# A change to a kernel

A Trainium2 kernel in raw Bass. Each change is traced through the code before it is run; then its result is given, and at the end why.

## The inputs

From the reference program:

~~~python
D_MODEL = 1024
BATCH = 1
SEQ = 1024
DEPTH = 2
DEC_BATCH = 1
DEC_SEQ = 32
PAST_LEN = 1024
CHUNK = 64
Q_BLOCK = 128
HEAD_DIM = 64
FOX_HEADS = 6
FOX_W = FOX_HEADS * HEAD_DIM
SWA_HEADS = 6
SWA_KV_HEADS = 2
SWA_GROUP = SWA_HEADS // SWA_KV_HEADS
SWA_W = SWA_HEADS * HEAD_DIM
SWA_KV_W = SWA_KV_HEADS * HEAD_DIM
WINDOW = 128
WINDOW_CHUNKS = WINDOW // CHUNK
MLA_HEADS = 4
MLA_Q_LORA = 256
MLA_KV_LORA = 128
MLA_NOPE = 64
MLA_ROPE = 32
MLA_V = 64
MLA_QK = MLA_NOPE + MLA_ROPE
MLA_W = MLA_HEADS * MLA_V
ROPE_BASE = 10000.0
MIX_W = FOX_W + SWA_W + MLA_W
D_FF = 2816
CONV_W = 3
EPS = 1e-6
NEG_INF = -1e30
IN_SIZES = (FOX_W, FOX_W, FOX_W, FOX_HEADS, SWA_W, SWA_KV_W, SWA_KV_W, MLA_Q_LORA, MLA_KV_LORA, MLA_ROPE)
IN_W = sum(IN_SIZES)
IN_CUTS = tuple(int(c) for c in np.cumsum(IN_SIZES)[:-1])
kernel_name = 'hybrid_fox_swa_mla_convffn_stream_step'
~~~

The reference program's inputs, by name, type and shape:

~~~text
x_prompt: float32 [1, 1024, 1024]
x_sample: float32 [1, 32, 1024]
cache_fox_k: float32 [2, 1, 1024, 6, 64]
cache_fox_v: float32 [2, 1, 1024, 6, 64]
cache_fox_logf: float32 [2, 1, 1024, 6]
cache_swa_k: float32 [2, 1, 128, 2, 64]
cache_swa_v: float32 [2, 1, 128, 2, 64]
cache_mla_ckv: float32 [2, 1, 1024, 128]
cache_mla_krope: float32 [2, 1, 1024, 32]
state_ffn_conv: float32 [2, 1, 2, 2816]
g_norm1: float32 [2, 1024]
w_in: float32 [2, 1024, 2214]
b_fox_f: float32 [2, 6]
g_fox_q: float32 [2, 64]
g_fox_k: float32 [2, 64]
g_swa_q: float32 [2, 64]
g_swa_k: float32 [2, 64]
swa_sinks: float32 [2, 6]
g_mla_cq: float32 [2, 256]
g_mla_ckv: float32 [2, 128]
w_mla_uq: float32 [2, 256, 384]
w_mla_ukv: float32 [2, 128, 512]
g_mla_q: float32 [2, 96]
g_mla_k: float32 [2, 96]
g_mix_out: float32 [2, 1024]
w_out: float32 [2, 1024, 1024]
g_norm2: float32 [2, 1024]
w_ffn_up: float32 [2, 1024, 5632]
w_ffn_conv: float32 [2, 3, 2816]
b_ffn_conv: float32 [2, 2816]
w_ffn_down: float32 [2, 2816, 1024]
~~~

## The kernel

This version passes the check below. Parts that the changes do not touch are left out, as marked.

~~~python
import itertools
import math
from contextlib import ExitStack, contextmanager
import numpy as np
import concourse.bass as bass
from concourse import mybir
F32 = mybir.dt.float32
F32R = mybir.dt.float32r
ACT = mybir.ActivationFunctionType
ALU = mybir.AluOpType
AX = mybir.AxisListType.X
P = 128
# ... lines 13 to 17 left out
TOK = SEQ + DEC
DC = D // P
QT = SEQ // P
# ... lines 21 to 23 left out
HD = 64
FOXH, SWAH, SWAKV, MLAH = 6, 6, 2, 4
# ... lines 26 to 47 left out
    def __init__(self, eng, sem, base=0):
        self.eng, self.sem, self.base, self.n = eng, sem, base, 0
# ... lines 50 to 59 left out
def bcast(ap, shape, *axes):
    for a in axes:
        ap = ap.unsqueeze(a)
    return ap.broadcast_to(shape)
C_ID, C_TRI, C_ONE, C_MFOX, C_MMLA, C_COS = 0, 128, 256, 384, 512, 640
# ... lines 65 to 71 left out
def const_table():
# ... lines 73 to 80 left out
    inv = (np.float32(10000.0) ** (-np.arange(half, dtype=np.float32) / np.float32(half))).astype(np.float32)
# ... lines 82 to 104 left out
class Places:
# ... lines 106 to 114 left out
    XT, Y = LO, LO
    END = LO + 33792
    ROW_OF_PROJ = 4 * IN_W
# ... lines 118 to 130 left out
class Rows:
    def __init__(self, k, lay):
        self.k, self.lay = k, lay
        sem = k.sems["vec"]
        self.rows_in, self.scaled = sem["r"], sem["d"]
# ... lines 136 to 138 left out
    def load(self, sp):
        k, lay = self.k, self.lay
        for at, src in self.free:
            sp.dma_start(k.row[:, at:at + src.shape[1]], src[lay].partition_broadcast(P)).then_inc(self.rows_in, 16)
    def scale(self, dve):
        row = self.k.row
# ... lines 145 to 147 left out
        last.then_inc(self.scaled, 1)
        dve.wait_ge(self.scaled, 1)
        mq = row[:, R_MQ:R_MQ + MQK]
        dve.tensor_tensor(mq, mq, row[:, R_MK:R_MK + MQK], ALU.mult).then_inc(self.scaled, 1)
class Load:
    def __init__(self, nc, k, places, bank):
        self.k, self.bank = k, bank
        sem = k.sems["tok"]
# ... lines 156 to 159 left out
        row = places.ROW_OF_PROJ
# ... lines 161 to 188 left out
    def turn_vectors(self, pe, l):
        ident = self.k.const[:, C_ID:C_ID + P]
# ... lines 191 to 195 left out
        pe.transpose(self.bank[:, 7, (2 * l + 1) * P:(2 * l + 1) * P + self.rest], self.vst[0:self.rest, 2 * l + 1, :],
                     ident[0:self.rest, 0:self.rest]).then_inc(self.vec_turned, 1)
    def turn(self, pe, t):
        n, ident = self.rows(t), self.k.const[:, C_ID:C_ID + P]
# ... lines 200 to 216 left out
    def scalar(self, act, t):
# ... lines 218 to 220 left out
        act.activation(self.hi[:, :, at], self.gx[:, :, at], ACT.Copy).then_inc(self.hi_done, 1)
# ... lines 222 to 243 left out
    def vector_root(self, dve, t):
        k = self.k
        dve.wait_ge(self.rooted, t + 1)
        dve.reciprocal(k.rs1[:, t:t + 1], k.rs1[:, t:t + 1]).then_inc(self.inverted, 1)
# ... lines 248 to 255 left out
    def scale_ready(self, act, t):
        act.wait_ge(self.inverted, t + 1)
        act.wait_ge(self.tile_moved[t], 32)
class MixedNorm:
    GROUPS, EARLY = 2, 6
# ... lines 261 to 269 left out
        sem = k.sems["mix"]
# ... lines 271 to 317 left out
    def scalar(self, act, n):
        if 0 <= n < self.PIECES:
            c, at = self.piece(n)
            act.wait_ge(self.normed, self.pieces0 + n + 1)
            act.activation(self.hi[:, c, at], self.y[:, c, at], ACT.Copy).then_inc(self.hi_done, 1)
    lowered = 0
    def pool_upto(self, pool, upto):
        for n in range(self.lowered, min(upto, self.PIECES)):
            c, at = self.piece(n)
            pool.wait_ge(self.hi_done, self.pieces0 + n + 1)
            if n:
                pool.wait_ge(self.lo_done, self.pieces0 + n)
            pool.tensor_tensor(self.lo[:, c, at], self.y[:, c, at], self.hi[:, c, at].bitcast(F32), ALU.subtract)\
                .then_inc(self.lo_done, 1)
            self.lowered = n + 1
            if n < QT:
                v, inverse = self.keys
                pool.wait_ge(self.lo_done, self.pieces0 + n + 1)
                pool.tensor_tensor(v[:, n], v[:, n], bcast(inverse[:, n, :], [P, MLAH, MQK], 2), ALU.mult)\
                    .then_inc(self.keys_done, 1)
                pool.wait_ge(self.keys_done, QT * self.lay + n + 1)
    def last_pieces(self):
        return [(n, t, self.EARLY + c) for n, (t, c) in enumerate(itertools.product(range(NT), range(2)))]
    def last_scalar(self, act, bank):
# ... lines 342 to 351 left out
        for n, t, c in self.last_pieces():
            act.wait_ge(self.normed, self.last0 + n + 1)
            act.activation(self.hi[:, c, self.cols(t)], self.y[:, c, self.cols(t)], ACT.Copy).then_inc(self.hi_done, 1)
# ... lines 355 to 390 left out
class ProjectIn:
# ... lines 392 to 394 left out
        self.k, self.lay, self.bank, self.proj, self.beside, self.rows = k, lay, bank, proj, beside, rows
        S = places.SLOT
# ... lines 397 to 400 left out
        sem = k.sems["win"]
# ... lines 402 to 405 left out
    def steps(self, eng, body, first=0):
# ... lines 407 to 432 left out
    def split(self, act, step):
        i, b = divmod(step, 2)
        act.wait_ge(self.raw_in[b], 16 * i + 16)
        act.activation(self.whi[b][:, :, :], self.raw[b][:, :, :], ACT.Copy).then_inc(self.hi_done[b], 1)
# ... lines 437 to 462 left out
        k, per, NB, bank = self.k, self.per, self.NB, self.bank
# ... lines 464 to 490 left out
        self.ld = load
# ... lines 492 to 508 left out
def first_layer_in(nc, k, places, proj, prep):
    with nc.psum_tensor("bank_a", [P, 8, 512], F32) as bank:
        prep.use(bank[:, 3:5, :])
        rows, ld = Rows(k, 0), Load(nc, k, places, bank)
        pin = ProjectIn(nc, k, 0, places, bank, proj, prep, rows)
        front = FrontOfFirst(ld)
        with nc.Block() as block:
            @block.sync
            def _(sp):
                sp.dma_start(k.const[:, :], k.consts).then_inc(ld.const_in, 16)
# ... lines 519 to 539 left out
            def _(dve):
# ... lines 541 to 546 left out
                dve.wait_ge(ld.lo_done, TT)
                pin.vector_samples(dve)
                rows.scale(dve)
                dve.wait_ge(ld.tile_moved[QT], 32)
# ... lines 551 to 557 left out
class FrontOfNext:
# ... lines 559 to 562 left out
    def __init__(self, k, bank, tail, ffn):
        self.k, self.bank, self.tail, self.ffn = k, bank, tail, ffn
        sem = k.sems["next"]
        self.summed, self.rooted, self.inverted = sem["sum"], sem["rt"], sem["iv"]
# ... lines 567 to 576 left out
    def scalar_tile(self, act, t):
# ... lines 578 to 585 left out
        act.wait_ge(self.inverted, 1)
    def vector(self, dve):
# ... lines 588 to 590 left out
        dve.reciprocal(k.rs1[0:DEC, QT:TT], k.rs1[0:DEC, QT:TT]).then_inc(self.inverted, 1)
class Prepare:
# ... lines 593 to 601 left out
    def __init__(self, nc, k, lay, places, proj):
        self.k, self.lay, self.proj = k, lay, proj
        small = [places.SMALL]
        def T(n, shape):
            at = small[0]
            small[0] = at + 4 * math.prod(shape[1:])
            assert small[0] <= places.LOW
            return places.at(f"{n}_{lay}", shape, at)
# ... lines 610 to 616 left out
        sem = k.sems["fox"]
        self.cached, self.stored, self.act_steps, self.dve_steps = (sem[n] for n in ("cl", "st", "act", "dve"))
# ... lines 619 to 623 left out
    def load_store(self, sp, columns_ready):
# ... lines 625 to 634 left out
        sp.wait_ge(self.dve_steps, self.LATENTS)
# ... lines 636 to 640 left out
        sp.wait_ge(self.dve_steps, self.LOGF)
        out(k.fox_logf_p[lay, 0].rearrange("(t p) h -> p t h", p=P), lf[:, 0:QT])
        out(k.fox_logf_s[lay, 0], lf[0:DEC, QT])
        sp.wait_ge(self.dve_steps, self.FOX_K)
# ... lines 645 to 648 left out
    def scalar_latents(self, act):
        own = Steps(act, self.act_steps)
        eps = self.k.const[:, C_EPS:C_EPS + 1]
        act.wait_ge(self.dve_steps, self.LAT_SUMS)
# ... lines 653 to 655 left out
    def scalar_fox(self, act):
        x, ax, e, u, r, lf = (self.g[:, n] for n in range(6))
        own = Steps(act, self.act_steps, 3)
        act.wait_ge(self.dve_steps, self.FOX_SUMS)
        own.after(act.activation(e, ax, ACT.Exp, scale=-1.0))
        act.wait_ge(self.dve_steps, self.ONE_PLUS)
# ... lines 662 to 665 left out
    def vector(self, dve, columns_ready):
# ... lines 667 to 693 left out
        for n, (v, w, row) in enumerate(((self.cq, QLORA, R_CQ), (self.ckv, KVLORA, R_CKV))):
# ... lines 695 to 726 left out
        for at, row in ((FOXH, R_FK), (0, R_FQ)):
            v = self.fox[:, :, at:at + FOXH]
            own.after(dve.tensor_tensor(v, v, bcast(self.ssf[:, :, at:at + FOXH], [P, TT, FOXH, HD], 3), ALU.mult))
            own.after(dve.tensor_tensor(v, v, bcast(k.row[:, row:row + HD], [P, TT, FOXH, HD], 1, 1), ALU.mult))
        assert own.n == self.FOX_Q
class SwaHeads:
    NH = SWAH + SWAKV
    SCALED = 3 * TT
    def __init__(self, nc, k, lay, s, proj):
        self.k, self.lay, self.proj = k, lay, proj
        self.sq = s.enter_context(nc.sbuf_tensor("ssq" + k.tag, [P, 2, self.NH, HD], F32))
        self.ss = s.enter_context(nc.sbuf_tensor("sss" + k.tag, [P, TT, self.NH], F32))
        self.heads = proj[:, :, O_SQ:O_SV].rearrange("p t (h d) -> p t h d", d=HD)
        sem = k.sems["swa"]
        self.pool_steps, self.summed, self.inverse_steps, self.stored = (sem[n] for n in ("p", "sum", "inv", "st"))
        self.squared = self.scaled = False
# ... lines 743 to 749 left out
    def pool_upto(self, pool, upto):
        own = Steps(pool, self.pool_steps)
        if upto >= 8 and not self.squared:
            self.squared = True
            for t in range(TT):
                if t >= 2:
                    pool.wait_ge(self.summed, t - 1)
                own.after(pool.tensor_tensor(self.sq[:, t % 2], self.heads[:, t], self.heads[:, t], ALU.mult))
        if upto >= 20 and not self.scaled:
            self.scaled = True
            own = Steps(pool, self.pool_steps, TT)
            pool.wait_ge(self.inverse_steps, 2)
            row = lambda at, n: bcast(self.k.row[:, at:at + HD], [P, n, HD], 1)
            for t in range(TT):
                v = self.heads[:, t]
                own.after(pool.tensor_tensor(v, v, bcast(self.ss[:, t], [P, self.NH, HD], 2), ALU.mult))
                own.after(pool.tensor_tensor(v[:, 0:SWAH], v[:, 0:SWAH], row(R_SQ, SWAH), ALU.mult))
                own.after(pool.tensor_tensor(v[:, SWAH:], v[:, SWAH:], row(R_SK, SWAKV), ALU.mult))
# ... lines 768 to 772 left out
    def scalar(self, act, n):
        if n == 9:
            own = Steps(act, self.inverse_steps)
            act.wait_ge(self.summed, TT)
            own.after(act.activation(self.ss[:, :, :], self.ss[:, :, :], ACT.Ln, scale=1.0 / HD,
                                     bias=self.k.const[:, C_EPS:C_EPS + 1]))
            own.after(act.activation(self.ss[:, :, :], self.ss[:, :, :], ACT.Exp, scale=-0.5))
def fox_rows(nc, k, prep, frow):
    with ExitStack() as s:
        ps = s.enter_context(nc.psum_tensor("fps" + k.tag, [P, 2, 512], F32))
        psF = s.enter_context(nc.psum_tensor("fpsF" + k.tag, [P, QT, P], F32))
        sem = k.sems["fox"]
# ... lines 785 to 787 left out
        with nc.Block() as block:
# ... lines 789 to 802 left out
            def _(act):
                act.wait_ge(f_turned, 1)
                act.activation(frow[0][:, :], psF[0:FOXH, :, :].rearrange("p t n -> p (t n)"), ACT.Copy,
# ... lines 806 to 815 left out
def attend_prompt(nc, k, kind, heads, kdim, q_of, k_of, v_of, kv_of, yT, yc, frow=None, alibi=None, beside=None, also=None,
                  gain=None):
    swa, fox, mla = (kind == n for n in ("swa", "fox", "mla"))
    pairs = heads // 2
    R = pairs * QT
    AHEAD, RQ = 3, 4
    def first(i):
        return max(i - 1, 0) if swa else 0
    units = []
    for r in range(R):
        i = r % QT
        if i + 1 - first(i) <= 4:
            units.append((r, (0, 1), True))
        else:
# ... lines 830 to 836 stand in the diff
        kT = [T("kT" + n, [96, 2, 2, SEQ], F32R) for n in ("hi", "lo")]
        NPR = 3
        pr = T("pr", [P, NPR, 2, 512])
# ... lines 840 to 845 stand in the diff
        psX = s.enter_context(nc.psum_tensor("psX" + kind + k.tag, [P, 2, 2, P], F32))
# ... lines 847 to 854 stand in the diff
            return (i + 1 - first(i)) * P
        shared = [(j, width(r)) for j, (r, es, _) in enumerate(units) if len(es) == 2]
        def shared_to(j):
            return sum(1 for n, _ in shared if n <= j)
        def next_tile(m):
            if 1 <= m <= NU and units[m - 1][2] and units[m - 1][0] + AHEAD < R:
                return units[m - 1][0] + AHEAD
        def units_to(r):
            return sum(1 for u in units if u[0] <= r)
        with nc.Block() as block:
            @block.sync
            def _(sp):
                if swa:
                    sp.dma_start(bias[:, :, :], alibi).then_inc(loaded, 16)
                if fox:
                    for p in range(pairs):
# ... lines 871 to 874 left out
                        for n in range(2):
                            if p == 0:
                                sp.wait_ge((cleared, dve_cleared)[n], 1)
# ... lines 878 to 882 left out
                    also(sp)
            @block.gpsimd
            def _(pool):
                if kdim < 96:
                    jobs = [(kT[0][64:96, 0], 0.0), (qT[0][64:96], 0.0)] + [(qT[0][64:65], 1.0)] * fox + \
                           [(kT[0][64:96, 1], 0.0), (kT[1][64:96, 1], 0.0)]
# ... lines 889 to 895 stand in the diff
                    pool.wait_ge(inverted, n + 1)
                    if n:
# ... lines 898 to 904 stand in the diff
            def _(pe):
                def turn_tile(r):
                    p, i = divmod(r, QT)
                    if r:
                        pe.wait_ge(x_lo, r)
                    for e in range(2):
                        h = 2 * p + e
                        pe.transpose(psX[0:kdim, 0, e, :], q_of(h)[:, i, :], ident)
                        last = pe.transpose(psX[0:kdim, 1, e, :], k_of(kv_of(h))[:, i, :], ident)
# ... lines 914 to 920 stand in the diff
                        pe.wait_ge(x_lo, r + 1)
                        if kdim < 96 and m == 0:
                            pe.wait_ge(cleared, 2 + fox)
                            pe.wait_ge(dve_cleared, 2)
                        if kdim < 96 and r == QT:
                            pe.wait_ge(cleared, 4 + fox)
                        if fox:
                            pe.wait_ge(row_in[p % 2], 64 * (p // 2 + 1))
                        if m >= 2:
                            pe.wait_ge(expd, m - 1)
                        f, w = first(i) * P, width(r)
                        for e in es:
                            both = len(es) == 2
                            for a in range(0, w, 512):
# ... lines 935 to 937 left out
                                for j, (x, y) in enumerate(((0, 0), (0, 1), (1, 0))):
# ... lines 939 to 942 left out
                                    last = pe.matmul(bank[:, n - P:n], k.identr[:, :],
                                                     (k.mfoxr if fox else k.mmlar)[:, :], start=False, stop=True)
                        last.then_inc(scored, 1)
                    if next_tile(m):
                        turn_tile(next_tile(m))
                    j = m - 2
# ... lines 949 to 955 stand in the diff
                        if j:
                            pe.wait_ge(t_low, j)
                            pe.wait_ge(t_high, j)
                        for n, e in enumerate(es):
                            flat = pr[:, j % NPR, n, :] if len(es) == 2 else \
                                pr[:, j % NPR].rearrange("p e n -> p (e n)")
                            for b in range(nb):
                                last = pe.transpose(psT[:, 4 * n + b, :], flat[:, b * P:(b + 1) * P], ident)
                        last.then_inc(turned, 1)
                    j = m - 3
                    if 0 <= j < NU and units[j][2]:
                        r = units[j][0]
# ... lines 968 to 982 stand in the diff
                    p, i = divmod(r, QT)
                    act.wait_ge(x_done, r + 1)
                    act.activation(qT[0][0:kdim, r % RQ, :, :], psX[0:kdim, 0], ACT.Copy, scale=gain if mla else 1.0)
                    act.activation(kT[0][0:kdim, p % 2, :, i * P:(i + 1) * P], psX[0:kdim, 1], ACT.Copy)\
# ... lines 987 to 993 stand in the diff
                    if 0 <= j < NU:
                        r, es, _ = units[j]
                        nb = min(4, width(r) // P)
                        act.wait_ge(turned, j + 1)
                        if r >= 2:
                            act.wait_ge(mixed, r - 1)
                        act.activation(pT[:, r % 2, es[0], 0:nb, :], psT[:, 0:nb, :], ACT.Copy).then_inc(t_low, 1)
                    if m < NU:
                        r, es, _ = units[m]
                        w = width(r) + sink
# ... lines 1004 to 1006 left out
                        for n, e in enumerate(es):
                            src, dst = psS[:, m % 2], pr[:, m % NPR]
                            if len(es) == 2:
                                src, dst = src[:, n, :], dst[:, n, :]
                            else:
                                src, dst = (v.rearrange("p e n -> p (e n)") for v in (src, dst))
# ... lines 1013 to 1024 stand in the diff
            def _(dve):
                own = Steps(dve, dve_steps)
                def low_part(r):
                    p, i = divmod(r, QT)
                    dve.wait_ge(x_hi, r + 1)
                    hi = qT[0][0:kdim, r % RQ, :, :].bitcast(F32)
                    if mla:
# ... lines 1032 to 1036 left out
                    dve.tensor_tensor(kT[1][0:kdim, p % 2, :, at], psX[0:kdim, 1],
                                      kT[0][0:kdim, p % 2, :, at].bitcast(F32), ALU.subtract).then_inc(x_lo, 1)
                if kdim < 96:
                    dve.memset(kT[1][64:96, 0].bitcast(F32), 0.0).then_inc(dve_cleared, 1)
                    dve.memset(qT[1][64:96].bitcast(F32), 0.0).then_inc(dve_cleared, 1)
                for r in range(AHEAD):
# ... lines 1043 to 1049 stand in the diff
                        ne = len(es)
                        dve.wait_ge(scored, m + 1)
                        if swa:
                            v = psS[:, m % 2, :, 0:w]
                            dve.tensor_tensor(v, v, bias[:, h:h + 2, 2 * P - w:2 * P], ALU.add)
                            own.after(dve.tensor_copy(psS[:, m % 2, :, w], k.row[:, R_SINK + h:R_SINK + h + 2]))
                        v = psS[:, m % 2, :, 0:w + sink] if ne == 2 else \
                            psS[:, m % 2].rearrange("p e n -> p (e n)")[:, 0:w]
                        dve.tensor_reduce(nmax[:, m, 0:ne], v, AX, ALU.max, negate=True).then_inc(maxed, 1)
                    j = m - 1
                    if 0 <= j < NU:
# ... lines 1061 to 1068 stand in the diff
                            v = pr[:, j % NPR].rearrange("p e n -> p (e n)")[:, 0:w]
                            dve.tensor_scalar(v, v, rtot[:, j, 0:1], None, ALU.mult).then_inc(normed, 1)
                    j = m - 2
                    if 0 <= j < NU:
                        r, es, _ = units[j]
                        nb = width(r) // P
                        dve.wait_ge(turned, j + 1)
                        if r >= 2:
                            dve.wait_ge(mixed, r - 1)
                        if len(es) == 2:
                            dve.tensor_copy(pT[:, r % 2, 1, 0:nb, :], psT[:, 4:4 + nb, :]).then_inc(t_high, 1)
                        else:
# ... lines 1081 to 1086 stand in the diff
    RB = 928
    def __init__(self, k, lay, proj):
        self.k, self.lay = k, lay
        past = lambda a, w: proj[:, 0:QT, a:a + w]
        self.kc, self.vc = past(0, FOXH * HD), past(FOXH * HD, FOXH * HD)
        self.ckc, self.krc = past(768, KVLORA), past(896, ROPE)
        sem = k.sems["cache"]
# ... lines 1094 to 1103 left out
class SampleHeads:
    PAIRS, GROUPS = 3, 2
    ROWS = [P, P // 2]
# ... lines 1107 to 1110 left out
    OLD = WIN - CHUNK
    zeros = 7
    def __init__(self, nc, k, lay, places, proj, yT, fs, caches, sem, stack, psS, psT, psO, psQ,
                 queries_out):
        self.k, self.lay, self.proj, self.yT, self.fs, self.caches = k, lay, proj, yT, fs, caches
        self.psS, self.psT, self.psO, self.psQ, self.queries_out = psS, psT, psO, psQ, queries_out
        (self.zeroed, self.q_turned, self.q_done, self.turned, self.act_out, self.dve_out, self.swa_in, self.y_done,
         self.dve_steps) = (sem[n] for n in ("z", "qt", "qd", "t", "ta", "td", "in", "y", "d"))
        self.scored, self.maxed, self.expd, self.normed, self.mixed = (sem[n] for n in ("s", "m", "e", "n", "o"))
        tag = k.tag
        T = lambda n, shape: stack.enter_context(nc.sbuf_tensor(n + tag, shape, F32))
        hole = lambda n, shape, t, col: places.in_proj(n + tag, shape, t, col)
        self.kT = T("fkT", [P, self.PAIRS, PAST + DEC])
        self.pr = [T("fpr", [P, PAST + DEC]), self.kT[:, 0, :]]
        self.rb, self.rb_new = proj[0:64, 0:QT, caches.RB:caches.RB + P], hole("frb", [64, DEC], 4, 1760)
        self.lb, self.fq = hole("flb", [64, 2 * P], 1, 1440), hole("ffq", [64, DEC], 2, 1760)
        self.pT, self.pT_new = proj[:, 0:QT, 0:2 * P], hole("fpT", [P, 2 * P], 3, 1440)
# ... lines 1128 to 1130 left out
        self.spT = [hole("spT", [P, P], 7, 1632), T("spTn", [P, P]), T("spT1", [P, 64]), T("spTn1", [P, 64])]
        self.st, self.sink = hole("sst", [P, 4, 2, 2], 5, 1760), hole("ssink", [P, 2], 5, 1776)
    def row_of(self, swa, h):
        return HD * (h // (SWAH // SWAKV)) if swa else HD * (h % 2)
# ... lines 1135 to 1140 left out
    def zero(self, pool):
        jobs = ((self.qz[0][:, :, :], 0.0), (self.qz[1][:, :, :], 0.0), (self.rb[0:32], 0.0), (self.rb[32:64], 1.0),
                (self.rb_new[0:32, :], 0.0), (self.rb_new[32:64, :], 1.0), (self.fq[32:64, :], 0.0))
        for n, (v, value) in enumerate(jobs):
# ... lines 1145 to 1147 left out
    def turn_queries(self, pe):
        proj, ident = self.proj, self.k.const[:, C_ID:C_ID + P]
        for n in range(2 * self.PAIRS):
            at = (O_FQ, O_SQ)[n // self.PAIRS] + P * (n % self.PAIRS)
            pe.transpose(self.psO[:, n * DEC:(n + 1) * DEC], proj[0:DEC, QT, at:at + P], ident[0:DEC, 0:DEC])
        pe.transpose(self.psO[0:MQK, 256:256 + P], self.k.row[:, R_MQ:R_MQ + MQK], ident).then_inc(self.q_turned, 1)
    def place_queries(self, dve):
        dve.wait_ge(self.q_turned, 1)
        dve.wait_ge(self.zeroed, self.zeros)
        dve.tensor_copy(self.k.mgain[0:MQK, 0:1], self.psO[0:MQK, 256:257])
        for swa in range(2):
            for h in range(FOXH):
                e, r, n = 64 * (h % 2), self.row_of(swa, h), self.PAIRS * swa + h // 2
                dve.tensor_copy(self.qz[swa][r:r + HD, h // 2, DEC * (h % 2):DEC * (h % 2 + 1)],
                                self.psO[e:e + HD, n * DEC:(n + 1) * DEC])
        for h in range(SWAH):
            e = DEC * (h % 4)
            last = dve.tensor_copy(self.sink[e:e + DEC, h // 4:h // 4 + 1],
                                   self.k.row[e:e + DEC, R_SINK + h:R_SINK + h + 1])
        last.then_inc(self.q_done, 1)
    def place_gates(self, dve):
# ... lines 1169 to 1171 left out
        dve.tensor_tensor(self.lb[32:64, :].rearrange("p (a n) -> p a n", n=DEC),
                          const[32:64, C_SEL:C_SEL + n].rearrange("p (a n) -> p a n", n=DEC),
                          bcast(self.fq[32:64, :], [32, self.GROUPS * 4, DEC], 1), ALU.mult).then_inc(self.q_done, 1)
# ... lines 1175 to 1182 left out
    def bank_free(self, pe, n):
        if n == self.PROBS:
            pe.wait_ge(self.queries_out, TT)
        elif n > self.PROBS:
# ... lines 1187 to 1221 left out
    def turn_swa_keys(self, pe):
        ident, old = self.k.const[:, C_ID:C_ID + P], self.OLD
# ... lines 1224 to 1226 left out
        pe.transpose(self.psT[:, 1, 0:DEC], self.proj[0:DEC, QT, O_SK:O_SV], ident[0:DEC, 0:DEC]).then_inc(self.turned, 1)
    def take_swa_keys(self, act):
        act.wait_ge(self.turned, self.SWA_KEYS + 1)
        act.activation(self.skT[:, 0:self.OLD], self.psT[:, 0, 0:self.OLD], ACT.Copy)
        act.activation(self.skT[:, self.OLD:SKEYS], self.psT[:, 1, 0:DEC], ACT.Copy).then_inc(self.act_out, 1)
    def score_fox(self, pe, g):
        R, psS = self.ROWS[g], self.psS
# ... lines 1234 to 1236 left out
        if g:
            pe.wait_ge(self.expd[0], g)
# ... lines 1239 to 1248 left out
    def score_swa(self, pe, g):
        pe.wait_ge(self.q_done, 1)
        self.taken(pe, self.PROBS, 0)
        if g:
            pe.wait_ge(self.expd[1], g)
# ... lines 1254 to 1258 left out
    def scores(self, swa, g):
        R = self.ROWS[g]
        return self.psO[0:R, 0:SKEYS] if swa else self.psS[0:R].rearrange("p a n -> p (a n)")[:, 0:PAST + DEC]
    def probs(self, swa, g):
        R = self.ROWS[g]
# ... lines 1264 to 1266 left out
    def maxima(self, dve, own, swa, g):
        R, k, v, mx = self.ROWS[g], self.k, self.scores(swa, g), self.stat(0, swa, g)
# ... lines 1269 to 1278 left out
    def exponents(self, act, swa, g):
        mx = self.stat(0, swa, g)
        act.wait_ge(self.maxed[swa], g + 1)
        last = act.activation(self.probs(swa, g), self.scores(swa, g), ACT.Exp, bias=mx,
                              accum_out=self.stat(1, swa, g))
        if swa:
            last = act.activation(self.stat(3, swa, g), mx, ACT.Exp, bias=self.sink[0:self.ROWS[g], g:g + 1])
        last.then_inc(self.expd[swa], 1)
    def normalise(self, dve, own, swa, g):
        tot, rtot, pr = self.stat(1, swa, g), self.stat(2, swa, g), self.probs(swa, g)
        dve.wait_ge(self.expd[swa], g + 1)
# ... lines 1290 to 1292 left out
        dve.tensor_scalar(pr, pr, rtot, None, ALU.mult).then_inc(self.normed[swa], 1)
    def prob_job(self, n):
        return divmod(n - self.PROBS, 4)
    def turn_probs(self, pe, n):
        g, part = self.prob_job(n)
        R = self.ROWS[g]
        ident = self.k.const[0:R, C_ID:C_ID + R]
# ... lines 1300 to 1313 left out
    def take_probs(self, eng, copy, n):
        g, part = self.prob_job(n)
        R, psT = self.ROWS[g], self.bank(n)
# ... lines 1317 to 1326 left out
    def mix_fox(self, pe, p):
        g, e = p // 2, 64 * (p % 2)
        pe.wait_ge(self.caches.v_in, 16)
        pe.wait_ge(self.expd[0], self.GROUPS)
# ... lines 1331 to 1348 left out
    def place_pair(self, dve, swa, p):
        dve.wait_ge(self.mixed[swa], 1 if swa else p + 1)
        src = self.psO[:, 64 * p:64 * p + 64] if swa else self.psS[:, p, 0:64]
        for h in (2 * p, 2 * p + 1):
            e, r, c = 64 * (h % 2), self.row_of(swa, h), DEC * (h % 2)
            dve.tensor_copy(self.yT[e:e + HD, 3 * swa + p, SEQ:TOK], src[r:r + HD, c:c + DEC]).then_inc(self.y_done, 1)
    def group_done(self, eng, g):
        eng.wait_ge(self.y_done, 2 * FOXH - 2 if g else 2 * FOXH)
def latents_and_samples(nc, k, lay, places, proj, qm, km, vm, mixed, yT, fs, caches):
# ... lines 1358 to 1361 left out
    with own_semaphores(nc, "smp", "z qt qd t ta td in y d", [("s", 2), ("m", 2), ("e", 2), ("n", 2), ("o", 2)]) as sem, \
            ExitStack() as s:
        T = lambda n, shape: s.enter_context(nc.sbuf_tensor("m" + n + k.tag, shape, F32))
# ... lines 1365 to 1372 left out
        bank = lambda n: s.enter_context(nc.psum_tensor(n + k.tag, [P, 512], F32))
        psX, psQ, psK, psO = bank("mpsX"), bank("mpsQ"), bank("mpsK"), bank("mpsO")
        psS = s.enter_context(nc.psum_tensor("mpsS" + k.tag, [P, 3, 512], F32))
        psT = s.enter_context(nc.psum_tensor("mpsT" + k.tag, [P, 4, P], F32))
        (w_in, d, turned, x_out, q_done, k_done, q_out, k_out, k_squared, k_summed, q_summed, zeroed, inverse_steps) = (
            k.sems["mla"][n] for n in ("w", "dve", "t", "xo", "q", "k", "qo", "ko", "ksq", "ksum", "qsum", "z", "inv"))
        smp = SampleHeads(nc, k, lay, places, proj, yT, fs, caches, sem, s, psS, psT, psO, psQ, q_out)
        PROBS, PROMPT = smp.PROBS, mixed.GROUPS * NT
        prompt_banks, sample_banks = (psT[:, :, :].rearrange("p t n -> p (t n)"), psQ), (psX, psK)
        ident = k.const[:, C_ID:C_ID + P]
# ... lines 1383 to 1390 left out
        with nc.Block() as block:
# ... lines 1392 to 1477 left out
            def _(act):
                eps = k.const[:, C_EPS:C_EPS + 1]
                inverse = Steps(act, inverse_steps)
                copy = lambda dst, src, scale: act.activation(dst, src, ACT.Copy, scale=scale)
                def copy_turned(m):
# ... lines 1483 to 1487 left out
                    act.activation(cT[m % 2][:, c0:3, 0:n],
                                   psX[:, 0:3 * P].rearrange("p (c n) -> p c n", n=P)[:, c0:3, 0:n],
                                   ACT.Copy).then_inc(x_out, 1)
                copy_turned(0)
                for m in range(KT):
# ... lines 1493 to 1501 left out
                    act.activation(vm[0:n, j, :, :], kv[:, :, NOPE:], ACT.Copy).then_inc(k_out, 1)
# ... lines 1503 to 1625 left out
def attend_latent_sample(nc, k, q_new, tiles, yT, yc, weights):
# ... lines 1627 to 1631 left out
    with own_semaphores(nc, "lat", "qt qd x s d m e n t o y", [("xo", 2), ("to", 2)]) as sem, ExitStack() as s:
        T = lambda n, shape: s.enter_context(nc.sbuf_tensor("l" + n + k.tag, shape, F32))
        kT, qz, pr, pT = T("kT", [P, MLAH, keys]), T("qz", [P, MLAH, DEC]), T("pr", [P, keys]), T("pT", [P, TT, P])
        st = T("st", [P, 3])
        mx, tot, rtot = (st[:, n:n + 1] for n in range(3))
        psS = s.enter_context(nc.psum_tensor("lpsS" + k.tag, [P, NPC, 512], F32))
        psX = s.enter_context(nc.psum_tensor("lpsX" + k.tag, [P, 2, 4, P], F32))
        psQ = s.enter_context(nc.psum_tensor("lpsQ" + k.tag, [P, 4, P], F32))
        psO = s.enter_context(nc.psum_tensor("lpsO" + k.tag, [P, 2, 512], F32))
        (q_turned, q_done, x_done, scored, dve_steps, maxed, expd, normed, t_done, mixed, y_done, x_out, t_out) = (
            sem[n] for n in ("qt", "qd", "x", "s", "d", "m", "e", "n", "t", "o", "y", "xo", "to"))
        ident = k.const[:, C_ID:C_ID + P]
# ... lines 1644 to 1650 left out
        def unload_probs(eng, copy, b):
            for j in range(b, PJ, 2):
# ... lines 1653 to 1655 left out
                copy(pT[0:r, a:z, :], psX[0:r, b, 0:z - a, :]).then_inc(t_out[b], 1)
        with nc.Block() as block:
# ... lines 1658 to 1701 left out
            def _(act):
# ... lines 1703 to 1707 left out
                act.activation(pr[:, :].rearrange("p (a n) -> p a n", a=NPC), psS[:, :, 0:pw], ACT.Exp, bias=mx,
                               accum_out=tot).then_inc(expd, 1)
                unload_probs(act, copy, 0)
            @block.vector
            def _(dve):
# ... lines 1713 to 1721 left out
                dve.wait_ge(expd, 1)
                own.after(dve.reciprocal(rtot, tot))
                dve.tensor_scalar(pr[:, :], pr[:, :], rtot, None, ALU.mult).then_inc(normed, 1)
                unload_probs(dve, copy, 1)
                for p in range(pairs):
                    dve.wait_ge(mixed, p + 1)
                    for h in (2 * p, 2 * p + 1):
                        e, c = 64 * (h % 2), DEC * (h % 2)
                        dve.tensor_copy(yT[e:e + HD, yc + p, SEQ:TOK], psO[e:e + HD, p, c:c + DEC]).then_inc(y_done, 1)
def w_out_block(k, lay, step):
    return k.w_out[lay].rearrange("(c p) n -> p c n", p=P)[:, :, bass.ds(step * P, P)]
class ProjectOut:
    O = DC * NT
    def __init__(self, nc, k, lay, places):
        self.k, self.lay = k, lay
        S, tag = places.SLOT, f"_{lay}"
# ... lines 1738 to 1744 left out
        sem = k.sems["wout"]
        (self.raw_in, self.hi_w, self.lo_w, self.x_in, self.tile_done, self.added, self.x_hi, self.x_lo, self.squared,
         self.squares_added, self.summed, self.logged, self.rooted, self.x_out, self.x_all) = (
             sem[n] for n in ("raw", "hi", "lo", "x", "done", "add", "xh", "xl", "sq", "acc", "sum", "ln", "rs", "xo", "xa"))
# ... lines 1749 to 1771 left out
    def high(self, act, m):
# ... lines 1773 to 1776 left out
        act.activation(self.whi[:, self.slot(m)], self.raw[:, b], ACT.Copy).then_inc(self.hi_w[b], 1)
# ... lines 1778 to 1843 left out
    def tensor(self, pe, mixed):
        bank, y_hi, y_lo = self.bank, mixed.hi, mixed.lo
# ... lines 1846 to 1852 left out
        early, late = range(mixed.EARLY), range(mixed.EARLY, DC)
# ... lines 1854 to 1859 left out
        for m in range(2):
            for t in range(NT):
                mixed.last_split(pe, t)
                third(m, t, late).then_inc(self.tile_done[m], 1)
# ... lines 1864 to 1877 left out
class ConvFFN:
# ... lines 1879 to 1885 left out
    def __init__(self, nc, k, lay, places, bank, pout):
        self.k, self.lay, self.bank, self.pout = k, lay, bank, pout
# ... lines 1888 to 1896 left out
        self.tl = places.at("ftl" + tag, [2 * self.EXT * FC, P], places.TL)
        sem = k.sems["ffn"]
        (self.cleared, self.raw_in, self.hi_done, self.split, self.a_done, self.a_out, self.row_done, self.conv_steps,
         self.conv_done, self.gelu_done, self.b_done, self.b_out, self.u_hi, self.u_lo, self.p_done, self.p_out,
         self.t_done, self.t_out, self.stored, self.state_in, self.scaled) = (sem[n] for n in (
# ... lines 1902 to 1938 left out
    def store_state(self, sp):
        n = self.EXT * FC
        sp.wait_ge(self.t_out, 1)
        row = lambda d: d[self.lay, 0].rearrange("t (c p) -> (t c) p", p=P)
        sp.dma_start(row(self.k.ffn_conv_p), self.tl[0:n, :]).then_inc(self.stored, 16)
        sp.dma_start(row(self.k.ffn_conv_s), self.tl[n:2 * n, :]).then_inc(self.stored, 16)
# ... lines 1945 to 1952 left out
    def scale(self, pool, g, e):
# ... lines 1954 to 1958 left out
        pool.tensor_tensor(w, w, self.rsb[:, SEQ:TOK], ALU.mult).then_inc(self.scaled, 1)
    def pool(self, pool):
        A0, B0, D0, D1, A1, B1 = range(6)
        def body(g, n0, last=False):
# ... lines 1963 to 1982 left out
        k, whi, wlo, bank, pout = self.k, self.whi, self.wlo, self.bank, self.pout
# ... lines 1984 to 2040 left out
    def high_first(self, act, b):
        act.wait_ge(self.raw_in[b], 16)
        act.activation(self.whi[:, (self.A0, self.B0)[b]], self.raw[:, b], ACT.Copy).then_inc(self.hi_done, 1)
    def scalar(self, act):
# ... lines 2045 to 2047 left out
        def high_weights(g, roles, o):
            peeled = isinstance(g, int)
            for r in roles:
# ... lines 2051 to 2061 left out
                act.activation(self.whi[:, r], self.raw[:, o % 2], ACT.Copy).then_inc(self.hi_done, 1)
                o += 1
        def rows_of(g, e):
# ... lines 2065 to 2067 left out
            act.activation(ax[:, e, SB:SB + EXT], self.vst[:, :, bass.ds(ch, 1)].rearrange("p t c -> p (t c)"),
                           ACT.Copy).then_inc(self.state_in, 1)
# ... lines 2070 to 2072 left out
            act.activation(tl_v(EXT), ax[:, e, RW - EXT:RW], ACT.Copy).then_inc(self.row_done, 1)
            act.wait_ge(self.conv_done, 2 * g + (e + 1))
            act.activation(cb[:, e, :], cb[:, e, :], ACT.Gelu_apprx_tanh).then_inc(self.gelu_done, 1)
        def high_of(g, e):
# ... lines 2077 to 2080 left out
            act.activation(uhi[:, e, SEQ:TOK], cb[:, e, SB:CL], ACT.Copy).then_inc(self.u_hi, 1)
        def body(g, last=False):
# ... lines 2083 to 2099 left out
        act.activation(self.tl[:, :], self.bank[0:2 * EXT * FC, 5, 0:P], ACT.Copy).then_inc(self.t_out, 1)
    def vector(self, dve, behind):
        EXT, SB, CL, RW, REST, ax, cb, bank, rsb = (self.EXT, self.SB, self.CL, self.RW, self.REST, self.ax, self.cb,
                                                    self.bank, self.rsb)
# ... lines 2104 to 2135 left out
        def gate_of(g, e):
            dve.wait_ge(self.scaled, 2 * g + (e + 1))
# ... lines 2138 to 2181 left out
class Tail:
# ... lines 2183 to 2187 left out
        sem = k.sems["next"]
# ... lines 2189 to 2199 left out
    def scalar(self, act):
        for o in range(self.O):
# ... lines 2202 to 2204 left out
            act.activation(self.k.hi[:, m, at], x, ACT.Copy, scale=self.gain[:, m:m + 1]).then_inc(self.hi_done, 1)
# ... lines 2206 to 2232 left out
class StoreTokens:
    NB = 3
    def __init__(self, nc, k, lay, places, bank, ffn):
        self.k, self.bank, self.ffn = k, bank, ffn
        self.xout = [places.at(f"xout{b}", [P, D], places.WHI + o) for b, o in enumerate((0, 4096, 16384))]
        sem = k.sems["out"]
# ... lines 2239 to 2244 left out
    def turn(self, pe, t):
        n, ident = self.rows(t), self.k.const[:, C_ID:C_ID + P]
# ... lines 2247 to 2259 left out
    def scalar(self, act):
        for t in range(TT):
# ... lines 2262 to 2264 left out
            act.activation(self.xout[t % self.NB][0:self.rows(t), :], self.tile(t), ACT.Copy).then_inc(self.copied, 1)
# ... lines 2266 to 2274 left out
def layer_out(nc, k, lay, places, mixed, pout, proj, prep):
    last = lay == DEPTH - 1
    with nc.psum_tensor(f"bank_b{lay}", [P, 8, 512], F32) as bank:
        pout.bank = bank
# ... lines 2279 to 2357 left out
def own_semaphores(nc, name, singles, several=()):
    with ExitStack() as s:
        one = lambda n: s.enter_context(nc.semaphore(f"{name}_{n}"))
        sem = {n: one(n) for n in singles.split()}
        for n, m in several:
            sem[n] = [one(f"{n}{i}") for i in range(m)]
        yield sem
        restart(nc, [x for v in sem.values() for x in (v if isinstance(v, list) else [v])])
def program(nc, k):
# ... lines 2367 to 2390 left out
    with ExitStack() as s:
        T = lambda n, shape, dt=F32: s.enter_context(nc.sbuf_tensor(n, shape, dt))
        k.const = T("const", [P, C_N])
        k.identr, k.mfoxr, k.mmlar = (T(n, [P, P], F32R) for n in ("identr", "mfoxr", "mmlar"))
        k.vec, k.row, k.rs1 = [T(f"vec{l}", [P, V_N]) for l in range(DEPTH)], T("row", [P, R_N]), T("rs1", [P, TT + 1])
# ... lines 2396 to 2402 left out
        with own_semaphores(nc, "tok", "const vt vr t st g hi lo ss rt iv clr", [("x", TT), ("feat", DEPTH)]) as sem:
# ... lines 2404 to 2409 left out
def mixers(nc, k, lay, places, proj, prep, used):
    left, right = ExitStack(), ExitStack()
    def rt(n, shape, dt=F32, where=right):
        return where.enter_context(nc.sbuf_tensor(n + k.tag, shape, dt, side="right"))
    def keep(stack, n, size):
        stack.enter_context(nc.sbuf_tensor(n + k.tag, [P, size // 4], F32))
    keep(left, "proj_kept", places.SMALL)
    rt("y_kept", [P, (nc.sbuf_top - places.base - places.Y) // 4])
    yT = places.at("yT" + k.tag, [P, DC, TOK], places.Y)
    mixed, pout = MixedNorm(k, lay, places, yT), ProjectOut(nc, k, lay, places)
    cols = lambda o: (lambda h: proj[:, :, o + HD * h:o + HD * (h + 1)])
    caches = SampleCaches(k, lay, proj)
    with ExitStack() as f:
# ... lines 2423 to 2425 left out
        attend_prompt(nc, k, "fox", FOXH, HD, cols(O_FQ), cols(O_FK),
                      lambda h, t: proj[:, t, O_FV + HD * h:O_FV + HD * (h + 1)], lambda h: h, yT, 0, frow=frow,
                      beside=swa, also=swa.store)
# ... lines 2429 to 2435 left out
        mixed.roots = rt("yrs", [P, mixed.GROUPS, TOK], where=f)
        mixed.key_roots = rt("ykr", [P, QT, MLAH], where=f)
        mixed.keys = (km[:, QT:2 * QT], mixed.key_roots)
# ... lines 2439 to 2483 left out
~~~

## The check

Each version is built for the chip and then run in the instruction-level simulator with its race detector on. The run must end, and the outputs must be finite and agree with the reference within bounds. A version can fail by a data race, a semaphore race, a deadlock, NaN or inf, wrong values, a read of memory that it has not written, or a refusal by the build. The simulator fills memory that was never written with NaN and refuses most reads of bytes that still belong to an earlier tile.

## Change 1, to the kernel above

~~~diff
--- before.py
+++ after.py
@@ -830,7 +830,7 @@
             units += [(r, (0,), False), (r, (1,), True)]
     NU = len(units)
     sink = 1 if swa else 0
-    with own_semaphores(nc, "att", "clr ld x xh xl s m e n t tl th o y d iv pn dc", [("row", 2)]) as sem, \
+    with own_semaphores(nc, "att", "clr ld x xh xl s m e n t tl th o y d iv pn dc sc ty", [("row", 2)]) as sem, \
             ExitStack() as s:
         T = lambda n, shape, dt=F32: s.enter_context(nc.sbuf_tensor(n + kind + k.tag, shape, dt))
         qT = [T("qT" + n, [96, RQ, 2, P], F32R) for n in ("hi", "lo")]
@@ -840,6 +840,9 @@
         pT = T("pT", [P, 2, 2, 2 if swa else QT, P])
         st = T("st", [P, 3, NU, 2])
         nmax, tot, rtot = (st[:, n] for n in range(3))
+        late = not mla
+        if late:
+            inv, yrow = T("inv", [P, R, 2]), T("yrow", [P, 2, 2, HD])
         if swa:
             bias = T("bias", [P, SWAH, 2 * P])
         psS = s.enter_context(nc.psum_tensor("psS" + kind + k.tag, [P, 2, 2, 512], F32))
@@ -847,8 +850,8 @@
         psT = s.enter_context(nc.psum_tensor("psT" + kind + k.tag, [P, 8, P], F32))
         psO = s.enter_context(nc.psum_tensor("psO" + kind + k.tag, [P, 512], F32))
         (cleared, loaded, row_in, x_done, x_hi, x_lo, scored, maxed, expd, normed, turned, t_low, t_high, mixed,
-         y_done, dve_steps, inverted, pool_normed, dve_cleared) = (sem[n] for n in ("clr", "ld", "row", "x", "xh", "xl", "s", "m", "e", "n", "t", "tl",
-                                                "th", "o", "y", "d", "iv", "pn", "dc"))
+         y_done, dve_steps, inverted, pool_normed, dve_cleared, scaled, y_turned) = (sem[n] for n in ("clr", "ld", "row", "x", "xh", "xl", "s", "m", "e", "n", "t", "tl",
+                                                "th", "o", "y", "d", "iv", "pn", "dc", "sc", "ty"))
         ident = k.const[:, C_ID:C_ID + P]
         def width(r):
             i = r % QT
@@ -889,7 +892,9 @@
                     for n, (rows, value) in enumerate(jobs):
                         pool.memset(rows.bitcast(F32), value).then_inc(cleared, 1)
                         pool.wait_ge(cleared, n + 1)
-                for n, (j, w) in enumerate(shared):
+                if late and beside:
+                    beside.pool_upto(pool, NU)
+                for n, (j, w) in enumerate([] if late else shared):
                     if beside and j > n:
                         pool.wait_ge(pool_normed, n)
                         beside.pool_upto(pool, j - 4)
@@ -898,7 +903,7 @@
                         pool.wait_ge(pool_normed, n)
                     v = pr[:, j % NPR, :, 0:w]
                     pool.tensor_tensor(v, v, bcast(rtot[:, j, :], [P, 2, w], 2), ALU.mult).then_inc(pool_normed, 1)
-                if beside:
+                if beside and not late:
                     pool.wait_ge(pool_normed, len(shared))
                     beside.pool_upto(pool, NU)
             @block.tensor
@@ -914,7 +919,7 @@
                     last.then_inc(x_done, 1)
                 for r in range(AHEAD):
                     turn_tile(r)
-                for m in range(NU + 3):
+                for m in range(NU + 3 + late):
                     if m < NU:
                         r, es, ends = units[m]
                         p, i = divmod(r, QT)
@@ -949,7 +954,9 @@
                     if 0 <= j < NU:
                         r, es, _ = units[j]
                         nb = width(r) // P
-                        if len(es) == 2:
+                        if late:
+                            pe.wait_ge(expd, j + 1)
+                        elif len(es) == 2:
                             pe.wait_ge(pool_normed, shared_to(j))
                         else:
                             pe.wait_ge(normed, j + 1 - shared_to(j))
@@ -968,15 +975,29 @@
                         p, i = divmod(r, QT)
                         pe.wait_ge(t_low, j + 1)
                         pe.wait_ge(t_high, j + 1)
-                        if r:
+                        nb = width(r) // P
+                        if late and r:
+                            pe.wait_ge(scaled, r)
+                        elif r:
                             pe.wait_ge(y_done, r)
-                        nb = width(r) // P
-                        for b in range(nb):
+                        for e in range(2 if late else 0):
+                            for b in range(nb):
+                                last = pe.matmul(psO[:, 64 * e:64 * e + HD], pT[:, r % 2, e, b, :],
+                                                 v_of(kv_of(2 * p + e), first(i) + b), start=(b == 0), stop=(b == nb - 1))
+                        for b in range(0 if late else nb):
                             for e in range(2):
                                 last = pe.matmul(psO[64 * e:64 * e + HD, 0:P],
                                                  v_of(kv_of(2 * p + e), first(i) + b), pT[:, r % 2, e, b, :],
                                                  start=(b == 0), stop=(b == nb - 1))
                         last.then_inc(mixed, 1)
+                    j = m - 4
+                    if late and 0 <= j < NU and units[j][2]:
+                        r = units[j][0]
+                        pe.wait_ge(scaled, r + 1)
+                        if r:
+                            pe.wait_ge(y_done, r)
+                        pe.transpose(psO[:, P:2 * P], yrow[:, r % 2].rearrange("p e d -> p (e d)"), ident)\
+                          .then_inc(y_turned, 1)
             @block.scalar
             def _(act):
                 def high_part(r):
@@ -987,7 +1008,7 @@
                        .then_inc(x_hi, 1)
                 for r in range(AHEAD):
                     high_part(r)
-                for m in range(NU + 3):
+                for m in range(NU + 3 + late):
                     if next_tile(m):
                         high_part(next_tile(m))
                     j = m - 2
@@ -1013,12 +1034,13 @@
                             last = act.activation(dst[:, 0:w], src[:, 0:w], ACT.Exp, bias=nmax[:, m, n:n + 1],
                                                   accum_out=tot[:, m, n:n + 1])
                         last.then_inc(expd, 1)
-                    j = m - 3
+                    j = m - 3 - late
                     if 0 <= j < NU and units[j][2]:
                         r = units[j][0]
                         p, i = divmod(r, QT)
-                        act.wait_ge(mixed, r + 1)
-                        act.activation(yT[:, yc + p, i * P:(i + 1) * P], psO[:, 0:P], ACT.Copy).then_inc(y_done, 1)
+                        act.wait_ge(y_turned if late else mixed, r + 1)
+                        act.activation(yT[:, yc + p, i * P:(i + 1) * P], psO[:, P:2 * P] if late else psO[:, 0:P],
+                                       ACT.Copy).then_inc(y_done, 1)
                     if beside:
                         beside.scalar(act, m - 3)
             @block.vector
@@ -1043,7 +1065,7 @@
                     low_part(r)
                 if swa:
                     dve.wait_ge(loaded, 16)
-                for m in range(NU + 2):
+                for m in range(NU + 2 + 2 * late):
                     if m < NU:
                         r, es, _ = units[m]
                         w, h = width(r), 2 * (r // QT)
@@ -1061,8 +1083,11 @@
                         r, es, _ = units[j]
                         w = width(r)
                         dve.wait_ge(expd, j + 1)
-                        inverse = dve.reciprocal(rtot[:, j, 0:len(es)], tot[:, j, 0:len(es)])
-                        if len(es) == 2:
+                        inverse = dve.reciprocal(inv[:, r, es[0]:es[-1] + 1] if late else rtot[:, j, 0:len(es)],
+                                                 tot[:, j, 0:len(es)])
+                        if late:
+                            inverse.then_inc(inverted, 1)
+                        elif len(es) == 2:
                             inverse.then_inc(inverted, 1)
                         else:
                             own.after(inverse)
@@ -1081,6 +1106,15 @@
                             dve.tensor_copy(pT[:, r % 2, es[0], 4:nb, :], psT[:, 4:nb, :]).then_inc(t_high, 1)
                     if next_tile(m):
                         low_part(next_tile(m))
+                    j = m - 3
+                    if late and 0 <= j < NU and units[j][2]:
+                        r = units[j][0]
+                        dve.wait_ge(inverted, j + 1)
+                        dve.wait_ge(mixed, r + 1)
+                        if r >= 2:
+                            dve.wait_ge(y_turned, r - 1)
+                        dve.tensor_tensor(yrow[:, r % 2], psO[:, 0:P].rearrange("p (e d) -> p e d", e=2),
+                                          bcast(inv[:, r, :], [P, 2, HD], 2), ALU.mult).then_inc(scaled, 1)
                     if beside:
                         beside.vector(dve, m - 2)
 class SampleCaches:
~~~

### Trace

1. The diff, hunk by hunk.
- Two semaphores, `sc` and `ty`, join the `att` set as `scaled` and `y_turned`.
- `late = not mla`. Fox and swa get `inv` [P, R, 2] and `yrow` [P, 2, 2, HD] in SBUF.
- GpSimd no longer multiplies `pr` by `rtot` when late; `beside.pool_upto(pool, NU)` runs up front.
- TensorE runs one trip more. When late, probability transposes wait on `expd` instead of `pool_normed` or `normed`. The mix writes `psO[:, 64*e:64*e+HD]` with `pT` stationary and V moving, after `scaled >= r`. A new transpose writes `psO[:, P:2*P]` from `yrow` at j = m - 4.
- ScalarE copies `psO[:, P:2*P]` to `yT` one trip later, after `y_turned`.
- VectorE writes `inv`, and at j = m - 3 reads `psO[:, 0:P]`, writes `yrow` and raises `scaled`.

2. Space and shapes. R = 3 * 8 = 24, so `inv` takes 192 bytes a partition and `yrow` 1024. The growth is small and the total cannot be formed from the printed lines. The PSUM tensors are unchanged: `psS` 4 banks, `psX` 1, `psT` 2, `psO` 1, eight in all. `psO` is [P, 512] fp32, exactly 2 KiB, so columns 0:128 and 128:256 lie in one bank.

3. Mix arithmetic. `pT[:, r % 2, e, b, :]` holds keys on partitions and 128 queries in columns; V is keys by 64. The product is queries by 64, for e = 0 in columns 0:64 and e = 1 in 64:128. The e loop is outermost now. Does the second group's `start` damage the first? The Trainium skill's PSUM page says a first matmul clears the written bits of the whole bank on the 32-partition quadrants it writes, here all of them, not its data. Group e = 0 has already ended, and so has the mix when the transpose comes. The values stand.

4. Normaliser. A shared unit writes `inv[:, r, 0:2]`; a split fox row writes `inv[:, r, 0:1]` and then `inv[:, r, 1:2]`. Each unit raises `inverted` once, so `dve.wait_ge(inverted, j + 1)` covers both halves on the same engine. `yrow` is [P, 2, 64], `psO[:, 0:P]` viewed as e by d matches, and the broadcast of `inv[:, r, :]` gives [P, 2, 64]. VectorE has only one PSUM input there. The transpose of [128 queries, 128 (e d)] gives (e d) on partitions, which is what `yT[:, yc + p, ...]` holds. The arithmetic agrees with the old order.

5. Removed waits. `pool_normed` and `normed` ordered `pr` before its transpose; `pe.wait_ge(expd, j + 1)` replaces them, since nobody alters `pr` after the exponent. Reuse of `pr[m % 3]` is guarded in lines 1004 to 1006, which are left out. VectorE's `normed` branch sits in the `else` of the new `if late`, so it does not run for late. Line 1088's neighbours need no more of it.

6. Does moving `beside.pool_upto` up hang? In fox NU = 3 * (4 + 8) = 36, above both 8 and 20, so the squares run first and the scaling after `inverse_steps >= 2`. Those come from ScalarE at n == 9 after `summed` reaches TT; attention no longer waits on GpSimd's `pool_normed`. The body of `beside.vector` is left out, but no printed wait points back to form a cycle.

7. Cycle check of the new pipeline, swa, unit equals row. On trip m TensorE mixes row m-3, needing `scaled` from VectorE's trip m-1, and that needs the mix of trip m-1. It then transposes row m-4, needing `scaled >= m-3` (VectorE trip m-1) and `y_done >= m-4`, the copy on ScalarE trip m-1, which needs the transpose of TensorE trip m-1. Every edge runs forward. Last trip: m = NU + 3 = 27 for swa, transposing row 23, copied on ScalarE's trip 27. No hang appears.

8. `yrow` slots. VectorE writes `yrow[:, r % 2]` for row r = 2 after `y_turned >= 1`, so the transpose of row 0 has read slot 0. Bytes of `psO[:, 0:P]` are reused after `scaled >= r`, bytes of `psO[:, P:2*P]` after `y_done >= r`. Byte by byte these are ordered. The open question is the bank.

9. VectorE read against TensorE transpose, swa, trip m = 4. TensorE mixes row 1 and raises `mixed` to 2. Its next `psO` instruction is the transpose of row 0 (j = 0), behind `pe.wait_ge(scaled, 1)`; r is 0, so no `y_done` wait. `scaled` is 1 once row 0 was multiplied on VectorE's trip 3. VectorE on trip 4 waits `inverted >= 2`, `mixed >= 2`, and, r being 1, not `y_turned`. It then reads `psO[:, 0:P]`. The transpose writes `psO[:, 128:256]` at the same time. Does anything order them? The transpose needs `scaled >= 1`, not 2; the read needs no `y_turned`. Neither waits on the other.

10. A middle trip, m = 10: TensorE mixes row 7 (`mixed` = 8), then transposes row 6 on `scaled >= 7` and `y_done >= 6`. VectorE reads row 7 on `mixed >= 8` and `y_turned >= 6`, meaning row 5 turned. Row 6's transpose and row 7's read remain unordered. The overlap repeats on each such trip.

11. ScalarE as well. After `y_turned >= 7` it copies row 6 from `psO[:, 128:256]`. TensorE on trip 11 mixes row 8 behind `t_low >= 9`, `t_high >= 9` and `scaled >= 8`. On ScalarE's trip 10 the t_low of unit 8 and exponent 10 come before the copy of row 6, so neither proves the copy done; `x_lo` rests on `high_part` at the head of trip 10. The mix may write the bank under ScalarE's read. VectorE's read of row 7 and that copy are also unordered.

12. Is disjointness of columns a defence? The Trainium skill's PSUM page says two engines on one bank and the same 32-partition quadrant collide, even at disjoint columns, reads against reads included, and nothing stalls. All accesses here span 128 partitions. The kernel elsewhere respects this: `psT` is split by bank between ScalarE and VectorE, VectorE's `low_part` waits on `x_hi` before it touches `psX`, and `place_pair` for swa waits until the whole mix into `psO` is finished. The old psO had one writer and one reader, handed over by `mixed` and `y_done`.

13. Fox first rows (i < 4) are shared units in consecutive trips, so they repeat step 9 already in the first call, whose `psO` comes from the same printed line.

14. Weighing. Values, slots and waits are byte-clean and no hang is seen, so wrong values or deadlock rank low. The missing order between accesses to the `psO` bank by TensorE, VectorE and ScalarE is structural and present from fox's row 1. The forecast is a PSUM bank conflict reported as a race, with doubt only over whether disjoint columns are let through.

Verdict before the run: it fails with a data race (chance of passing: 17 in 100).

### Result

The version failed with a data race.

~~~text
PsumBankConflict: PSUM bank conflict (core 0): DVE READ(psOfox_0) and the earlier PE WRITE(psOfox_0) both use PSUM bank 7, partitions 0-31, and nothing orders them: the earlier instruction is PE instruction #2190 and engine DVE is only synchronized with PE instructions through #2189.
Prior Instruction I-2445 :  PE Matmult wait:S[att_sc]>=1 out=[dt.float32@psOfox_0_set+128:[[512, 128], [1, 128]]] in=[dt.float32@const_set:[[1409, 128], [1, 128]], dt.float32@yrowfox_0_set:[[256, 128], [1, 128]]] start_tensor_calc=True stop_tensor_calc=True is_transpose=True tile_size=(128, 128) tile_position=(0, 0)  update:S[att_ty]++1
Current Instruction I-3903 : DVE TensorTensor wait:S[att_o]>=2 out=[dt.float32@yrowfox_0_set+128:[[256, 128], [1, 128]]] in=[dt.float32@psOfox_0_set:[[512, 128], [1, 128]], dt.float32@invfox_0_set+2:[[48, 128], [1, 2], [0, 64]]] op=AluOpType.mult  update:S[att_sc]++1
~~~

## Trying a fix

Step 9 found this fault: PE instruction #2190 (I-2445, `att_sc` >= 1) is row 0's transpose, and I-3903 (`att_o` >= 2) is row 1's `psO` read; DVE is synchronized only through #2189. Step 11's ScalarE overlaps need the same cure: one row finishes with the bank before the next mix.

~~~diff
--- before.py
+++ after.py
@@ -970,4 +970,10 @@
                                 last = pe.transpose(psT[:, 4 * n + b, :], flat[:, b * P:(b + 1) * P], ident)
                         last.then_inc(turned, 1)
+                    j = m - 4
+                    if late and 0 <= j < NU and units[j][2]:
+                        r = units[j][0]
+                        pe.wait_ge(scaled, r + 1)
+                        pe.transpose(psO[:, P:2 * P], yrow[:, r % 2].rearrange("p e d -> p (e d)"), ident)\
+                          .then_inc(y_turned, 1)
                     j = m - 3
                     if 0 <= j < NU and units[j][2]:
@@ -977,7 +983,5 @@
                         pe.wait_ge(t_high, j + 1)
                         nb = width(r) // P
-                        if late and r:
-                            pe.wait_ge(scaled, r)
-                        elif r:
+                        if r:
                             pe.wait_ge(y_done, r)
                         for e in range(2 if late else 0):
@@ -991,12 +995,4 @@
                                                  start=(b == 0), stop=(b == nb - 1))
                         last.then_inc(mixed, 1)
-                    j = m - 4
-                    if late and 0 <= j < NU and units[j][2]:
-                        r = units[j][0]
-                        pe.wait_ge(scaled, r + 1)
-                        if r:
-                            pe.wait_ge(y_done, r)
-                        pe.transpose(psO[:, P:2 * P], yrow[:, r % 2].rearrange("p e d -> p (e d)"), ident)\
-                          .then_inc(y_turned, 1)
             @block.scalar
             def _(act):
~~~

Each row now runs mix, `scaled`, transpose, `y_turned`, copy, `y_done`, and only then the next mix, so the three engines take the bank in turn. On trip m the mix needs ScalarE's copy of trip m; that copy needs the transpose now issued before the mix, and VectorE's read of trip m-1, so no cycle appears. No space is added. The left-out `beside` bodies and a hidden fault in swa remain the risk. Chance of passing: 85 in 100.

The patched version passed the check.

The pass confirms that the patched version ends with agreeing values and no reported race; it was not run on a chip. The patch cures the fault: a row's transpose and copy now come before the next row's mix, and so before its read. No hunk was tested alone. "On trip m the mix needs ScalarE's copy of trip m" fails for fox's split rows, whose mix follows that copy by a trip. No other printed place needs mending.

## Why change 1 failed

The Trainium skill's PSUM page makes bank and 32-partition quadrant the unit of a collision between two engines, whichever columns are used, and the run applied the same unit. Before the change `psO` had one writer and one reader, handed over by `mixed` and `y_done`; After it, row 1's mix frees VectorE's read through `mixed`, while row 0's transpose, issued behind that mix, waits only for row 0's `scaled`; so TensorE may write the bank during the read.

A chip can be harmed: that page measures colliding accesses returning wrong data with an error and no arbitration. On this kernel that is not run.

The trace in hindsight. The forecast was right. Step 9 decided it, and step 13 placed it in fox, as the message does. The result settles the doubt in step 14 over disjoint columns: they are not let through. Step 11's further pairs, the mix of row 8 or the read of row 7 against ScalarE's copy of row 6, were not reported, since the run stopped at an earlier pair; the patched version orders them as well, because the mix there waits on `y_done`. Step 5 on reuse of `pr`, step 6 on `beside.vector` and step 12 on `place_pair` lean on left-out lines.

To carry over. When a change adds an access to a PSUM bank that several engines use, check the order of every pair of accesses by different engines per bank and 32-partition quadrant, not per column, and look first at the instruction issued just after the semaphore that frees the reader.
